# A change to a kernel

A Trainium2 kernel in raw Bass. Each change is traced through the code before it is run; then its result is given, and at the end why.

## The inputs

From the reference program:

~~~python
D_MODEL = 1024
BATCH = 1
SEQ = 1024
DEPTH = 1
GRID_W = 64
HEAD_DIM = 64
D_MIX = D_MODEL
A_HEADS = 8
A_KV_HEADS = 2
B_HEADS = 8
A_WIDTH = A_HEADS * HEAD_DIM
A_KV_WIDTH = A_KV_HEADS * HEAD_DIM
B_WIDTH = B_HEADS * HEAD_DIM
SPLITS = (A_WIDTH, A_KV_WIDTH, A_KV_WIDTH, A_WIDTH, B_WIDTH, B_WIDTH, B_WIDTH, B_WIDTH)
D_IN = sum(SPLITS)
Q_BLOCK = 128
AXIS_DIM = HEAD_DIM // 2
ROPE_PAIRS = AXIS_DIM // 2
ROPE_THETA = 10000.0
NA_KH = 8
NA_KW = 16
NA_COL_BLOCK = 16
NA_BAND = NA_COL_BLOCK + NA_KW
EPS = 1e-6
A_HEAD_DIM = 64
A_WIDTH_2 = A_HEADS * A_HEAD_DIM
DECAY_LORA = 64
ICLR_LORA = 64
DECAY_SCALE = 0.6065306597
GN_EPS = 64e-5
QK_NOPE_DIM = 64
QK_ROPE_DIM = 32
V_HEAD_DIM = 64
Q_LORA_RANK = 256
KV_LORA_RANK = 128
B_WIDTH_2 = B_HEADS * V_HEAD_DIM
NORM_EPS = 1e-6
N_BRANCHES = 2
SHIFT_COLS = 3 * A_WIDTH_2 + DECAY_LORA + ICLR_LORA
IN_COLS = SHIFT_COLS + A_WIDTH_2 + Q_LORA_RANK + KV_LORA_RANK + QK_ROPE_DIM + B_WIDTH_2 + N_BRANCHES * D_MODEL
def setup_inputs(seed=0):
    out = dict(first_inputs(seed))
    for name, value in second_inputs(seed + 1).items():
        if name != "x":
            out[name + "_2"] = value
    return out
def setup_inputs(seed=0):
    import zlib
    import numpy as np
    out = dict(_drawn_inputs(seed))
    spreads = {}
    factors = {'norm_gain': 8.0,
     'q_norm_a': 8.0,
     'k_norm_a': 8.0,
     'na_rpb': 8.0,
     'b_gate_2': 8.0,
     'k_k_2': 49.144,
     'gn_bias_2': 58.593,
     'g_q_2': 8.0,
     'g_kv_2': 7.947,
     'w0_2': 3.376,
     'w_decay_up_2': 6.012,
     'w_iclr_up_2': 2.888,
     'k_a_2': 8.0,
     'gn_gain_2': 8.0}
    for name, (base, spread) in spreads.items():
        noise = np.random.default_rng([zlib.crc32(name.encode()), seed]).standard_normal(out[name].shape)
        drawn = base * np.exp(spread * noise) if base else spread * noise
        out[name] = __import__('jax').numpy.asarray(drawn.astype(out[name].dtype))
    for name, factor in factors.items():
        out[name] = (out[name] * factor).astype(out[name].dtype)
    return out
~~~

## The kernel

This version passes the check below. Parts that the changes do not touch are left out, as marked.

~~~python
from contextlib import ExitStack
import numpy as np
import concourse.bass as bass
from concourse import mybir
F = mybir.dt.float32
R = mybir.dt.float32r
I32 = mybir.dt.int32
ALU = mybir.AluOpType
ACT = mybir.ActivationFunctionType
X = mybir.AxisListType.X
KB = 1024
T = 1024
D = 1024
NT = 8
# ... lines 15 to 60 left out
class Event:
    tables_known = False
    def __init__(self, sem, engine=None, step=1):
        self.sem, self.engine, self.step, self.n, self.at = sem, engine, step, 0, {}
    def up(self, key):
        self.n += self.step
        self.mark(key)
        if self.engine is not None:
            self.engine.last = (self.sem, self.n)
        return self.step
# ... lines 71 to 76 left out
class Engine:
    def __init__(self):
        self.last, self.at = None, {}
    def end(self, phase):
        self.at[phase] = self.last
# ... lines 82 to 91 left out
        self.engine, self.seen = engine, {}
    def wait_ge(self, sem, value):
        if Event.tables_known and value and self.seen.get(id(sem), 0) < value:
            self.seen[id(sem)] = value
            self.engine.wait_ge(sem, value)
# ... lines 97 to 100 left out
def tile128(i):
    return slice(128 * i, 128 * i + 128)
def half512(half):
    return slice(512 * half, 512 * half + 512)
def build(nc, a, out):
    ctx = ExitStack()
    with ctx:
        EVENTS = []
        def event(name, engine=None, step=1):
            EVENTS.append(Event(ctx.enter_context(nc.semaphore(name)), engine, step))
            return EVENTS[-1]
        def landing(name):
            return event("d_" + name, None, 16)
        BASE = nc.sbuf_base + (-nc.sbuf_base) % 32
        count = [0]
        def sb(shape, dt, offset):
            count[0] += 1
            return nc.alloc_sbuf_tensor_at(f"t{count[0]}", shape, dt, offset=BASE + offset)
        PE, ACTE, DVE, POOL = Engine(), Engine(), Engine(), Engine()
        EVERY = (PE, ACTE, DVE, POOL)
        ps_all = ctx.enter_context(nc.psum_tensor("ps", [128, 4096], F))
        banks = [ps_all[:, 512 * i:512 * (i + 1)] for i in range(8)]
        ALL = tuple(range(8))
        HIGH = tuple(range(6))
        where = {}
        def psum(key):
            return banks[where.get(key, 0)]
        RA, RW, RC, RS, W0 = 0, 64 * KB, 104 * KB, 108 * KB, 114 * KB
        AH = sb([128, 8, T], R, RA)
        AL = sb([128, 8, T], R, RA + 32 * KB)
# ... lines 131 to 136 left out
        STAT = sb([128, 512], F, RS + 1024)
# ... lines 138 to 140 left out
        RSM = sb([128, 16], F, RS + 4160)
# ... lines 142 to 224 left out
        YBH = sb([128, 4, T], R, W0 + 32 * KB)
        YBL = sb([128, 4, T], R, W0 + 48 * KB)
        ZT = sb([128, 4, T], F, W0)
        RSB = [sb([128, 128], F, W0 + 64 * KB + 512 * i) for i in range(2)]
        ZTH = sb([128, 4, T], F, W0 + 48 * KB)
        YAH = sb([128, 4, T], R, W0 + 16 * KB)
        YAL = sb([128, 4, T], R, W0 + 64 * KB)
        GA = [sb([128, T], F, W0 + (80 + 4 * i) * KB) for i in range(2)]
        MG = sb([128, 4, T], F, W0)
# ... lines 234 to 241 stand in the diff
        def mask(col, n):
            return bc(cst(col, 64), 1, n)
        def vec(name, k=0):
            return VT[:, VOFF[name] + k:VOFF[name] + k + 1]
        def ch3(t_):
            return t_.rearrange("p (c t) -> p c t", t=64)
        def dram(name, shape):
            return nc.dram_tensor(name, shape, F, kind="Internal").ap()
        band_d = dram("band_bias", [8, 16, 3, 15, 32])
        bias_d = dram("tile_bias", [8, 2, 128, 1152])
        vg_d = dram("values_and_gates", [4, T, 256])
        x2_d = dram("x2_spill", [T, D])
# ... lines 254 to 282 left out
        MERGES = [(br, n + m) for n in (0, 2) for br in (1, 0) for m in range(2)]
        for br, n in MERGES:
            wplan.append(([a[("w_out_a_2", "w_out_b_2")[br]][:, 256 * n:256 * n + 256]], 4, 256))
# ... lines 286 to 293 left out
            return 2 if b == OUT1 + 3 else (b + (b > OUT1 + 3)) % 2
        def wbefore(b):
            return next((x for x in range(b - 1, -1, -1) if wslot(x) == wslot(b)), None)
        def wview(pair, b):
            return pair[wslot(b)][:, 0:wsize(b)].rearrange("p (k c) -> p k c", k=wplan[b][1])
        d_cst, d_gain1, d_gain2, d_w, d_cos, d_sin, d_qg, d_kg, d_vec, d_posi, d_rpb, d_gb = (landing(n) for n in (
            "cst", "gain1", "gain2", "w", "cos", "sin", "qg", "kg", "vec", "posi", "rpb", "gb"))
        d_first = [landing(f"first{p}") for p in range(4)]
        d_band = [landing(f"band{n}") for n in range(2)]
        d_vb = [landing(f"vb{b}") for b in range(4)]
# ... lines 304 to 310 stand in the diff
        d_za = [landing(f"za{n}") for n in range(2)]
        d_y = [landing(f"y{n}") for n in range(2)]
        d_ga = [landing(f"ga{n}") for n in range(2)]
        d_ya = [landing(f"ya{n}") for n in range(4)]
        def by(engine, *those):
            return [event(n, engine) for n in those]
        dense_mm, tile_tr, vec_tr, head_tr, score_mm, prob_tr, value_mm = by(
            PE, "dense_mm", "tile_tr", "vec_tr", "head_tr", "score_mm", "prob_tr", "value_mm")
        prep_mm, turn_tr, gram_mm, inv_mm, plan_mm, chain_mm, norm_mm, lat_tr = by(
            PE, "prep_mm", "turn_tr", "gram_mm", "inv_mm", "plan_mm", "chain_mm", "norm_mm", "lat_tr")
        w_hi, square, tile_hi, qkv_out, rope_sq, gate_a, split_hi, head_q, prob, prob_hi, value_t = by(
            ACTE, "w_hi", "square", "tile_hi", "qkv_out", "rope_sq", "gate_a", "split_hi", "head_q", "prob", "prob_hi", "value_t")
        qk_hi, v_out, g_out, dense_out, prep_a, inv_a, plan_a, norm_a, lat_a, merge_a = by(
            ACTE, "qk_hi", "v_out", "g_out", "dense_out", "prep_a", "inv_a", "plan_a", "norm_a", "lat_a", "merge_a")
        w_lo_v, norm_v, tile_lo, rope_v, gain_v, split_lo, head_k, top, prob_lo, attn_v, pos_v, vec_v, band_hi = by(
            DVE, "w_lo_v", "norm_v", "tile_lo", "rope_v", "gain_v", "split_lo", "head_k", "top", "prob_lo", "attn_v", "pos_v", "vec_v", "band_hi")
        qk_lo, mixed_v, resid_v, prep_v, gram_v, inv_v, plan_v, chain_v, norm2_v, lat_v, merge_v = by(
            DVE, "qk_lo", "mixed_v", "resid_v", "prep_v", "gram_v", "inv_v", "plan_v", "chain_v", "norm2_v", "lat_v", "merge_v")
        half_p, w_lo, power_p, rope_p, zero_p, prep_p, lat_p, band_lo = by(
            POOL, "half_p", "w_lo", "power_p", "rope_p", "zero_p", "prep_p", "lat_p", "band_lo")
        EARLY = (0, 1, 2, 3, OUT1 - 1, OUT1, OUT1 + 1, UKV - 1, *range(UKV + 2 + len(MERGES), len(wplan) - 1))
        class Weights:
            def __init__(self, fetch=None, part=None, left=None):
                self.b, self.ready, self.coming, self.ticks = -1, 0, None, [0, 0]
                self.fetch, self.part, self.left = fetch, part, left
# ... lines 336 to 341 left out
            def split(self, rest):
# ... lines 343 to 345 left out
                for p in range(m, wlast(n) + 1 if rest and not n else m + 1):
                    if self.part:
                        self.part(n, p)
# ... lines 349 to 351 left out
                elif rest:
# ... lines 353 to 371 left out
            def leave(self, *others):
                for b in (*others, self.b):
                    if self.left:
                        self.left(b)
                if self.ready == self.b + 1:
                    self.split(True)
# ... lines 378 to 490 left out
        def pe_program(e, w):
# ... lines 492 to 499 left out
            def bank(key, choice, *emptied):
                rot[0] += 1
                return bank_at(key, choice[rot[0] % len(choice)], *emptied)
# ... lines 503 to 510 left out
            def product(dst, lefts, rights, key, ready=None):
# ... lines 512 to 519 left out
                m.then_inc(dense_mm.sem, dense_mm.up(key))
# ... lines 521 to 952 left out
            def late():
                for _ in range(LANDED + 8):
                    yield
                for g in range(2):
                    for k in range(3):
# ... lines 958 to 961 left out
                        m.then_inc(lat_tr.sem, lat_tr.up(("ct", k, g)))
# ... lines 963 to 974 left out
            def keys(j, half):
                ps = bank(("km", j, half), ALL, (lat_v, ("km", j, half)), (lat_a, ("km", j, half)))
                w.wait_ge(*lat_a["ct", 2, half])
                w.wait_ge(*lat_v["ct", 2, half])
# ... lines 979 to 981 left out
            for half in range(2):
# ... lines 983 to 986 left out
                m.then_inc(lat_tr.sem, lat_tr.up(("kr", half)))
# ... lines 988 to 995 left out
            for i in range(NT):
                for g in range(2):
                    ps = bank(("qn", i, g), ALL, (lat_a, ("qn", i, g)))
                    w.wait_ge(*lat_a["ct", 1, i // 4])
                    w.wait_ge(*lat_v["ct", 1, i // 4])
# ... lines 1001 to 1008 left out
            def latent_scores(n):
# ... lines 1010 to 1017 left out
                w.wait_ge(*lat_v["kr", 1])
                if h:
                    w.wait_ge(*d_kr["all"])
# ... lines 1021 to 1065 left out
            PE.end("latent")
            for x, (br, n) in enumerate(MERGES):
                hi, lo = enter()
                wt.ahead()
                acts = ((YAH, YAL), (YBH, YBL))[br]
                for c in range(2):
                    for half in range(2):
                        key = ("mg", x, c, half)
                        ps = bank(key, ALL, (merge_v, (x, c, half, "gate")))
                        def ready(k):
                            if br:
                                w.wait_ge(*lat_a["yb", k, half])
                                w.wait_ge(*(lat_v if (k, half) == (3, 0) else lat_p)["yb", k, half])
                            else:
                                w.wait_ge(*merge_a["ya", k])
                                w.wait_ge(*merge_v["ya", k])
                        by_columns(ps, c, half, hi, lo, 4, key, acts, ready)
                wt.leave()
            PE.end("merged")
# ... lines 1085 to 1091 stand in the diff
                    by_tokens(ps[:, 0:256], i, hi, lo, 8, ("wo", n, i), ready=ready)
                wt.leave()
        def act_program(e, w):
            def first_weights(p):
                o = slice(512 * p, 512 * p + 512)
                w.wait_ge(*d_first[p]["all"])
                e.activation(WHI[0][:, o], WST[:, o], ACT.Copy).then_inc(w_hi.sem, w_hi.up((0, p)))
            def part(b, p):
                if b == 0:
                    return
                o = slice(512 * p, min(512 * p + 512, wsize(b)))
                w.wait_ge(*d_w[b])
                if wbefore(b) is not None:
                    w.wait_ge(*dense_mm["block", wbefore(b)])
                if wslot(b) == 2:
                    for q in EVERY:
                        w.wait_ge(*q["attention b"])
                e.activation(WHI[wslot(b)][:, o], WST[:, o], ACT.Copy).then_inc(w_hi.sem, w_hi.up((b, p)))
            wt = Weights(part=part)
            def tile_part(phase, i, g):
                key = (phase, i, g)
                w.wait_ge(*tile_tr[key])
                e.activation(AH[:, 4 * g:4 * g + 4, tile128(i)], psum(key).rearrange("p (k c) -> p k c", c=128), ACT.Copy).then_inc(
# ... lines 1115 to 1118 left out
            def norm_square(phase, i, src, junk, c0):
                w.wait_ge(*ACTE.last or (None, 0))
                e.activation(junk, src, ACT.Square, accum_out=STAT[:, c0 + i:c0 + i + 1]).then_inc(square.sem, square.up((phase, i)))
            w.wait_ge(*d_x[0]["in"])
            norm_square("x", 0, XS[0][:, :], JUNK[:, :], 0)
# ... lines 1124 to 1126 left out
            def rope_squares(i, n):
# ... lines 1128 to 1132 left out
                e.activation(TMP[:, 256:256 + 64 * heads], QKV[:, i, c0:c0 + 64 * heads], ACT.Square).then_inc(rope_sq.sem, rope_sq.up((i, n)))
            for n in range(3):
                wt.enter()
                c0 = (512, 0, 256)[n]
                for i in range(NT):
                    if n == 0:
                        for m in (1, 2) if i == 0 else (i + 2,):
                            if m < NT:
                                w.wait_ge(*d_x[m]["in"])
                                norm_square("x", m, XS[m][:, :], JUNK[:, :], 0)
# ... lines 1143 to 1147 left out
                    w.wait_ge(*dense_mm["qkv", n, i])
                    e.activation(QKV[:, i, c0:c0 + 256], psum(("qkv", n, i))[:, 0:256], ACT.Copy).then_inc(qkv_out.sem, qkv_out.up((n, i)))
# ... lines 1150 to 1153 left out
            def split_queries(kv, i):
# ... lines 1155 to 1157 left out
                e.activation(QS[:, :, 0, :].bitcast(R), QKV[:, i, 256 * kv:256 * kv + 256].rearrange("p (h c) -> p h c", c=64), ACT.Copy).then_inc(
                    split_hi.sem, split_hi.up(("q", kv, i)))
            def split_keys(kv, i):
# ... lines 1161 to 1163 left out
                e.activation(KS[:, 0:2, :].bitcast(R), bc(QKV[:, i, 512 + 64 * kv:576 + 64 * kv], 1, 2), ACT.Copy).then_inc(
                    split_hi.sem, split_hi.up(("k", kv, i)))
            def head_queries(kv, i):
# ... lines 1167 to 1169 left out
                e.activation(QT[:, :, tile128(i)], psum(("q", kv, i)).rearrange("p (h c) -> p h c", c=128), ACT.Copy).then_inc(
                    head_q.sem, head_q.up((kv, i)))
            for n in range(2):
                wt.enter()
                for i in range(6 if n else NT):
                    wt.tick(12)
                    w.wait_ge(*dense_mm["ga", n, i])
                    if (n, i) == (0, 0):
                        for k in range(NT):
                            w.wait_ge(*norm_v["x", k])
# ... lines 1180 to 1200 left out
            for n in range(-1, 64 + 5):
                i, step = n // 4, n % 4
                if n >= 8 and step == 0:
# ... lines 1204 to 1206 left out
                    e.activation(GTA[:, :], psum(("ot", i - 2))[:, 256:512], ACT.Copy).then_inc(value_t.sem, value_t.up(i - 2))
                if 0 <= n < 64:
# ... lines 1209 to 1212 left out
                    e.activation(kept[:, 0:4, tile], psum(("t", n, 0)).rearrange("p (k c) -> p k c", c=128), ACT.Copy).then_inc(prob_hi.sem, prob_hi.up((n, 0)))
                if n + 1 < 64:
# ... lines 1215 to 1218 left out
                    e.activation(PB[z % 2][:, :], ps_all[:, 1024 * (z % 2):1024 * (z % 2) + 1024], ACT.Exp, bias=NMX[:, z % 16:z % 16 + 1],
                                 scale=1.0, accum_out=RSM[:, z % 16:z % 16 + 1]).then_inc(prob.sem, prob.up(z))
                if n < 1:
                    t = n + 7
                    wt.tick(12)
                    w.wait_ge(*dense_mm["ga", 1, t])
# ... lines 1225 to 1236 left out
            def values_and_gates(p, i):
                z = 8 * p + i
                wt.tick(12)
                w.wait_ge(*dense_mm["vg", p, i])
                if z > 3:
                    w.wait_ge(*d_vgs[z % 4][z - 4])
                e.activation(VGS[z % 4][:, 0:128], psum(("vg", p, i))[:, 0:128], ACT.Copy, scale=0.5).then_inc(v_out.sem, v_out.up((p, i)))
# ... lines 1244 to 1246 left out
            def band_prob(m, s):
                c = (2 * m + s) % 16
                w.wait_ge(*top[m, s])
                e.activation(PBN[m % 3][s][:, :], PBN[m % 3][s][:, :], ACT.Exp, bias=NMX[:, c:c + 1], scale=1.0, accum_out=RSM[:, c:c + 1]).then_inc(
                    prob.sem, prob.up((m, s)))
            def band_turned(m):
                for s in range(2):
                    w.wait_ge(*prob_tr[m, s])
                    e.activation(PBN[m % 3][s][:, :], psum(("t", m, s))[:, 0:384], ACT.Copy).then_inc(prob_hi.sem, prob_hi.up((m, s)))
            def band_value(m):
# ... lines 1257 to 1259 left out
                e.activation(GTT[m % 2][:, :], psum(("ot", m))[:, 128:256], ACT.Copy).then_inc(value_t.sem, value_t.up(m))
            def mixed_part(i):
                w.wait_ge(*attn_v[15, "out"])
                w.wait_ge(*dense_mm["q", 3, 1])
                e.activation(AH[:, 0:4, tile128(i)], QKV[:, i, 0:512].rearrange("p (k c) -> p k c", c=128), ACT.Copy).then_inc(tile_hi.sem, tile_hi.up(("m", i)))
            def band_part(p, r):
                w.wait_ge(*attn_v[B_Z + 8 * p + 4 * r + 3, "out"])
                w.wait_ge(*dense_mm["q", 3, 1])
                e.activation(by_band(AH[:, 4 + p, half512(r)]), banded(MIXT[:, p, half512(r)]), ACT.Copy).then_inc(tile_hi.sem, tile_hi.up(("b", p, r)))
# ... lines 1269 to 1272 left out
            for p in range(4):
                wt.enter()
                for x, (what, half) in enumerate(QK):
                    wt.tick(24)
                    w.wait_ge(*dense_mm[what, p, half])
                    if what == "q":
                        e.activation(banded(QH[:, half512(half)]), by_band(psum(("band", what, p, half))), ACT.Copy).then_inc(
                            qk_hi.sem, qk_hi.up((what, p, half)))
                    else:
                        e.activation(KH[:, half512(half)], psum(("band", what, p, half)), ACT.Copy, scale=0.125).then_inc(qk_hi.sem, qk_hi.up((what, p, half)))
# ... lines 1283 to 1357 left out
            def unit(il, u):
# ... lines 1359 to 1378 left out
                e.activation(E2[:, :], KK[:, :], ACT.Square).then_inc(prep_a.sem, prep_a.up((u, "kk2")))
# ... lines 1380 to 1392 left out
                def turn(name):
                    w.wait_ge(*turn_tr[u, name])
                    pv = psum((u, ("turn", name)))[:, 0:TU].rearrange("p (m c) -> p m c", c=128)
                    if name == "a":
                        e.activation(ZA_[:, 0:MP, 0:64], pv[:, :, 0:64], ACT.Copy)
                        e.activation(ZA_[:, MP:2 * MP, 0:64], pv[:, :, 64:128], ACT.Copy).then_inc(prep_a.sem, prep_a.up((u, "turn", "a")))
                    else:
                        e.activation({"b": S.BHN, "k": S.KHN, "v": S.VNN}[name][:, :, :], pv, ACT.Copy).then_inc(prep_a.sem, prep_a.up((u, "turn", name)))
# ... lines 1401 to 1412 left out
                def blocks_out(key, dst):
                    w.wait_ge(*inv_mm[u, key])
                    pv = psum((u, key))[:, 0:64 * CU_].rearrange("p (x c) -> p x c", x=CU_)
                    e.activation(dst, pv, ACT.Copy).then_inc(inv_a.sem, inv_a.up((u, key)))
# ... lines 1417 to 1434 left out
                for q in range(2):
                    pq = slice(64 * q, 64 * q + 64)
                    e.activation(S.BF[pq, :, 64 * q:64 * q + 64], pv[pq], ACT.Copy).then_inc(inv_a.sem, inv_a.up((u, "f", q)))
# ... lines 1438 to 1440 left out
                for name, dst in (("mt", None), ("g", S.GS), ("q", None), ("y", S.YL)):
                    if dst is not None:
                        w.wait_ge(*plan_mm[u, name])
                        for q in range(2):
                            pv = psum((u, (name, q)))[:, 0:64 * MP].rearrange("p (m c) -> p m c", c=64)
                            o = dst[:, :, :].rearrange("p (m q) c -> p m q c", q=2)[:, :, q, :]
                            e.activation(o, pv, ACT.Copy).then_inc(plan_a.sem, plan_a.up((u, name, q)))
# ... lines 1448 to 1460 left out
                e.activation(E1[:, :], S.YT[:, :], ACT.Square).then_inc(norm_a.sem, norm_a.up((u, "yc2")))
# ... lines 1462 to 1464 left out
            def late():
                for _ in range(LANDED):
                    yield
                for x in range(4):
                    w.wait_ge(*d_cn[x // 2]["all"])
                    two = slice(2 * x, 2 * x + 2)
                    e.activation(SQC[:, two, :], CN[:, two, 0:384], ACT.Square).then_inc(lat_a.sem, lat_a.up(("sq", x)))
# ... lines 1472 to 1474 left out
                for g in range(2):
                    for k in range(3):
                        w.wait_ge(*lat_tr["ct", k, g])
                        e.activation(CTH[:, k, half512(g)], psum(("ct", k, g)), ACT.Identity, scale=vec("g_q", k) if k < 2 else vec("g_kv")).then_inc(
                            lat_a.sem, lat_a.up(("ct", k, g)))
# ... lines 1480 to 1500 left out
            def keys(j, half):
                w.wait_ge(*dense_mm["km", j, half])
                w.wait_ge(*lat_v["km", j, half])
                e.activation(KTM[0:64, 2 * j + 1, half512(half)], psum(("km", j, half))[64:128, :], ACT.Copy).then_inc(lat_a.sem, lat_a.up(("km", j, half)))
            for j, half in KEYS_FIRST:
                keys(j, half)
            def turn_queries(i):
                w.wait_ge(*lat_tr["qt", i, 1])
                e.activation(QTM[:, 4:8, tile128(i)], psum(("qt", i, 1))[0:96, :].rearrange("p (h c) -> p h c", c=128), ACT.Copy).then_inc(
                    lat_a.sem, lat_a.up(("qt", i, 1)))
            wt.enter()
            for i in range(NT):
                for g in range(2):
                    w.wait_ge(*dense_mm["qn", i, g])
                    if i > 1:
                        w.wait_ge(*lat_tr["qt", i - 2, 1])
                    e.activation(QN[i % 2][:, 384 * g:384 * g + 384], psum(("qn", i, g))[:, 0:384], ACT.Copy, scale=96.0 ** -0.5).then_inc(
# ... lines 1518 to 1528 left out
            def latent_products(tiles):
                for i in tiles:
                    w.wait_ge(*dense_mm["vn", i])
                    e.activation(VN[:, i, :], psum(("vn", i)), ACT.Copy, scale=0.5).then_inc(lat_a.sem, lat_a.up(("vn", i)))
            def split_outputs(k, half):
                w.wait_ge(*attn_v["latent", 8 * k + 7 - half])
                e.activation(YBH[:, k, half512(half)], ZT[:, k, half512(half)], ACT.Copy).then_inc(lat_a.sem, lat_a.up(("yb", k, half)))
            def spread_sums(x):
# ... lines 1537 to 1540 left out
                e.activation(RSB[x % 2].rearrange("p (s c) -> p s c", s=2), bc(RIN[:, c:c + 3:2], 2, 64), ACT.Copy).then_inc(lat_a.sem, lat_a.up(("sums", x)))
            for n in range(64 + 5):
                if m_valued(n + 1) is not None:
                    spread_sums(m_valued(n + 1))
                if 2 <= n < 66:
# ... lines 1546 to 1551 left out
                    e.activation(pt[:, 512 * half:wd], psum(("t", z, half))[:, 0:wd - 512 * half], ACT.Copy).then_inc(prob_hi.sem, prob_hi.up((z, half)))
                if n == 0:
                    latent_products(range(2))
                if n < 64:
# ... lines 1556 to 1560 left out
                    e.activation(p, ps_all[:, 512 * b0:512 * b0 + wd], ACT.Exp, bias=NMX[:, z % 16:z % 16 + 1], scale=1.0,
                                 accum_out=RSM[:, z % 16:z % 16 + 1]).then_inc(prob.sem, prob.up(z))
# ... lines 1563 to 1566 left out
                elif n == 13:
                    wt.fetch_next()
                    wt.split(True)
                if n in (3, 11, 27, 43):
                    k = (n + 5) // 16
                    w.wait_ge(*d_zt["all"])
                    e.activation(ZTH[:, k, :], ZT[:, k, :], ACT.Tanh, scale=0.5).then_inc(lat_a.sem, lat_a.up(("zt", k)))
                elif n > 16 and n % 16 in (3, 4):
                    split_outputs(n // 16 - 1, 4 - n % 16)
            ACTE.end("latent")
            for q in EVERY:
                w.wait_ge(*q["latent"])
            w.wait_ge(*vec_v["vec"])
            for x, (br, n) in enumerate(MERGES):
                wt.enter()
                wt.ahead()
                for c in range(2):
                    u = 2 * x + c
                    ct = 2 * n + c
                    w.wait_ge(*d_ga[u % 2][u])
                    e.activation(GA[u % 2][:, :], GA[u % 2][:, :], ACT.Sigmoid, bias=vec("b_gate", 8 * br + ct)).then_inc(merge_a.sem, merge_a.up(("gate", u)))
                    if x < 2:
                        j = 2 * x + c
                        w.wait_ge(*d_ya[j]["in"])
                        e.activation(YAH[:, j, :], YAL[:, j, :].bitcast(F), ACT.Copy).then_inc(merge_a.sem, merge_a.up(("ya", j)))
                    for half in range(2):
                        wt.tick(12)
                        if br == 0:
# ... lines 1595 to 1612 stand in the diff
            def first_weights(p):
                o = slice(512 * p, 512 * p + 512)
                w.wait_ge(*w_hi[0, p])
                e.tensor_tensor(WLO[0][:, o], WST[:, o], WHI[0][:, o].bitcast(F), ALU.subtract).then_inc(w_lo_v.sem, w_lo_v.up(p))
            def mean_square(phase, i, c0):
                w.wait_ge(*square[phase, i])
                e.tensor_scalar(STAT[:, c0 + 8 + i:c0 + 9 + i], STAT[:, c0 + i:c0 + i + 1], 1.0 / D, 1e-6, ALU.mult, ALU.add).then_inc(
                    norm_v.sem, norm_v.up(("ms", phase, i)))
            def normed(phase, i, src, dst, gain, c0, key):
                w.wait_ge(*power_p[phase, i])
                e.scalar_tensor_tensor(out=dst, in0=src, scalar=STAT[:, c0 + 16 + i:c0 + 17 + i], in1=gain, op0=ALU.mult, op1=ALU.mult).then_inc(
                    norm_v.sem, norm_v.up(key))
            def tile_rest_part(phase, i, g):
                key = (phase, i, g)
                w.wait_ge(*tile_hi[key])
                e.tensor_tensor(AL[:, 4 * g:4 * g + 4, tile128(i)], psum(key).rearrange("p (k c) -> p k c", c=128),
                                AH[:, 4 * g:4 * g + 4, tile128(i)].bitcast(F), ALU.subtract).then_inc(tile_lo.sem, tile_lo.up(key))
# ... lines 1630 to 1632 left out
            def first_norm(i):
                mean_square("x", i, 0)
                w.wait_ge(*d_gain1["all"])
                normed("x", i, XS[i][:, :], XS[i][:, :], GAIN1[:, :], 0, ("x", i))
            def rope_stat(n, j0):
                return STAT[:, j0 + 64 + 32 * n:j0 + 64 + 32 * n + 8 * HEADS[n][1]]
            def rope_sum(i, n):
                heads = HEADS[n][1]
                w.wait_ge(*rope_sq[i, n])
                e.tensor_reduce(rope_stat(n, 0)[:, heads * i:heads * i + heads], TMP[:, 256:256 + 64 * heads].rearrange("p (h c) -> p h c", c=64),
                                X, ALU.add).then_inc(rope_v.sem, rope_v.up(("sum", (i, n))))
            def rope_mean(n):
                w.wait_ge(*rope_v["sum", (NT - 1, n)])
                e.tensor_scalar(rope_stat(n, 96), rope_stat(n, 0), 1.0 / 64, 1e-6, ALU.mult, ALU.add).then_inc(rope_v.sem, rope_v.up(("mean", n)))
            def rope(i, n):
# ... lines 1648 to 1652 left out
                w.wait_ge(*power_p["rope", n])
# ... lines 1654 to 1700 left out
            def split_queries(kv, i):
                w.wait_ge(*split_hi["q", kv, i])
                e.tensor_tensor(QS[:, :, 1, :], QKV[:, i, 256 * kv:256 * kv + 256].rearrange("p (h c) -> p h c", c=64), QS[:, :, 0, :],
                                ALU.subtract).then_inc(split_lo.sem, split_lo.up(("q", kv, i)))
            def split_keys(kv, i):
                w.wait_ge(*split_hi["k", kv, i])
                e.tensor_tensor(KS[:, 2:4, :], bc(QKV[:, i, 512 + 64 * kv:576 + 64 * kv], 1, 2), KS[:, 0:2, :], ALU.subtract).then_inc(
# ... lines 1708 to 1731 left out
            def maximum(src, z, key=None):
                e.tensor_reduce(NMX[:, z % 16:z % 16 + 1], src, X, ALU.max, negate=True).then_inc(top.sem, top.up(key or z))
# ... lines 1734 to 1820 left out
            def band_first(p, r):
                w.wait_ge(*attn_v[B_Z + 8 * p + 4 * r + 3, "out"])
                w.wait_ge(*dense_mm["q", 3, 1])
                e.tensor_copy(by_band(AH[:, 4 + p, half512(r)]), banded(MIXT[:, p, half512(r)])).then_inc(band_hi.sem, band_hi.up((p, r)))
            def band_part(p, r):
                w.wait_ge(*tile_hi["b", p, r])
                w.wait_ge(*attn_v[B_Z + 8 * p + 4 * r + 3, "out"])
                e.tensor_tensor(by_band(AL[:, 4 + p, half512(r)]), banded(MIXT[:, p, half512(r)]), by_band(AH[:, 4 + p, half512(r)]).bitcast(F), ALU.subtract).then_inc(
# ... lines 1829 to 1962 left out
            def unit(il, u):
# ... lines 1964 to 1985 left out
                    i.then_inc(norm2_v.sem, norm2_v.up((u, key, "mean")))
# ... lines 1987 to 2137 left out
                e.tensor_tensor(YT[:, :], YT[:, :], psum((u, "center"))[:, 0:TU], ALU.subtract).then_inc(*normal("yc"))
# ... lines 2139 to 2154 left out
            def late():
# ... lines 2156 to 2159 left out
                for x in range(4):
                    two = slice(2 * x, 2 * x + 2)
                    w.wait_ge(*lat_a["sq", x])
                    for s, cols in ((0, slice(0, 256)), (1, slice(256, 384))):
                        e.tensor_reduce(s_in[:, s, two], SQC[:, two, cols], X, ALU.add).then_inc(*latent(("sum", x, s)))
# ... lines 2165 to 2167 left out
                for s, width in ((0, 256), (1, 128)):
                    e.tensor_scalar(s_ms[:, s, :], s_in[:, s, :], 1.0 / width, 1e-6, ALU.mult, ALU.add).then_inc(*latent(("ms", s)))
# ... lines 2170 to 2174 left out
                w.wait_ge(*power_p["latent"])
                for g in range(2):
                    for i in range(4 * g, 4 * g + 4):
                        e.tensor_scalar(CN[:, i, 0:256], CN[:, i, 0:256], STAT[:, 96 + 2 * i:97 + 2 * i], None, ALU.mult).then_inc(*latent(("cq", i)))
                        e.tensor_scalar(CN[:, i, 256:384], CN[:, i, 256:384], STAT[:, 97 + 2 * i:98 + 2 * i], None, ALU.mult).then_inc(*latent(("cn", i)))
                    yield
                for g in range(2):
                    for k in range(3):
                        w.wait_ge(*lat_a["ct", k, g])
                        e.scalar_tensor_tensor(out=CTL[:, k, half512(g)], in0=psum(("ct", k, g)), scalar=vec("g_q", k) if k < 2 else vec("g_kv"),
                                               in1=CTH[:, k, half512(g)].bitcast(F), op0=ALU.mult, op1=ALU.subtract).then_inc(*latent(("ct", k, g)))
# ... lines 2186 to 2209 left out
            def keys(j, half):
                w.wait_ge(*dense_mm["km", j, half])
                e.tensor_copy(KTM[0:64, 2 * j, half512(half)], psum(("km", j, half))[0:64, :]).then_inc(*latent(("km", j, half)))
            for j, half in KEYS_FIRST:
                keys(j, half)
            for half in range(2):
                w.wait_ge(*lat_tr["kr", half])
                e.tensor_copy(KTM[64:96, 0, half512(half)], psum(("kr", half))[0:32, :]).then_inc(*latent(("kr", half)))
# ... lines 2218 to 2230 left out
            DVE.end("latent queries")
            for m in range(3):
                w.wait_ge(*d_stage[m]["all"])
            for q in EVERY:
# ... lines 2235 to 2238 left out
            def half_gate(k):
                w.wait_ge(*lat_a["zt", k])
# ... lines 2241 to 2271 left out
                    maximum(ps, z)
                if n > 2 and n % 4 in (3, 0) and n < 65:
                    latent_sums((n - 3) // 4 * 2 + (n - 3) % 4)
                if n in (4, 13, 29, 45):
                    half_gate((n + 3) // 16)
            w.wait_ge(*lat_a["yb", 3, 0])
            e.tensor_tensor(YBL[:, 3, half512(0)], ZT[:, 3, half512(0)], YBH[:, 3, half512(0)].bitcast(F), ALU.subtract).then_inc(*latent(("yb", 3, 0)))
            DVE.end("latent")
            for q in EVERY:
# ... lines 2281 to 2286 stand in the diff
                for c in range(2):
                    u, ct, g = 2 * x + c, 2 * n + c, 2 * (n % 2) + c
                    z = u % 2
                    if x < 2:
                        j = 2 * x + c
                        w.wait_ge(*merge_a["ya", j])
                        e.tensor_tensor(YAL[:, j, :], YAL[:, j, :].bitcast(F), YAH[:, j, :].bitcast(F), ALU.subtract).then_inc(*merged(("ya", j)))
                    for half in range(2):
                        hs = half512(half)
                        w.wait_ge(*dense_mm["mg", x, c, half])
                        w.wait_ge(*merge_a["gate", u])
                        if br:
                            if n >= 2:
                                w.wait_ge(*merge_v["m", 3, 1])
                            e.tensor_tensor(MG[:, g, hs], psum(("mg", x, c, half)), GA[z][:, hs], ALU.mult).then_inc(*merged((x, c, half, "gate")))
                        else:
                            if (n, c) != (0, 0):
                                w.wait_ge(*merge_a["m", ct - 1, half])
                                w.wait_ge(*merge_v["m", ct - 1, half])
# ... lines 2306 to 2327 stand in the diff
            e.dma_start(GAIN1[:, :], a["norm_gain"][0].partition_broadcast(128)).then_inc(d_gain1.sem, d_gain1.up("all"))
            e.memset(HALF[:, :], -0.5).then_inc(half_p.sem, half_p.up("all"))
            def part(b, p):
                if b == 0 and p != 1:
                    return
                o = slice(512 * p, min(512 * p + 512, wsize(b)))
                w.wait_ge(*w_hi[b, p])
                if wbefore(b) is not None:
                    w.wait_ge(*dense_mm["block", wbefore(b)])
                if wslot(b) == 2:
                    for q in EVERY:
                        w.wait_ge(*q["attention b"])
                e.tensor_tensor(WLO[wslot(b)][:, o], WST[:, o], WHI[wslot(b)][:, o].bitcast(F), ALU.subtract).then_inc(w_lo.sem, w_lo.up((b, p)))
            wt = Weights(part=part)
            def power(dst, src, n, key):
                w.wait_ge(*half_p["all"])
                e.tensor_tensor(dst, src, HALF[:, 0:n], ALU.pow).then_inc(power_p.sem, power_p.up(key))
            def norm_power(phase, i, c0):
                w.wait_ge(*norm_v["ms", phase, i])
                power(STAT[:, c0 + 16 + i:c0 + 17 + i], STAT[:, c0 + 8 + i:c0 + 9 + i], 1, (phase, i))
# ... lines 2348 to 2355 left out
            def turn_table(what, m):
# ... lines 2357 to 2361 left out
                else:
                    w.wait_ge(*d_sin["all"])
                    for f in range(2):
                        for x in range(2):
                            o = slice(32 * x + 16 * f, 32 * x + 16 * f + 16)
# ... lines 2367 to 2370 left out
            for n in range(3):
# ... lines 2372 to 2384 left out
                w.wait_ge(*rope_v["mean", n])
# ... lines 2386 to 2415 left out
            for n in range(NT):
                w.wait_ge(*tile_hi["m", n])
                w.wait_ge(*attn_v[15, "out"])
                e.tensor_tensor(AL[:, 0:4, tile128(n)], QKV[:, n, 0:512].rearrange("p (k c) -> p k c", c=128), AH[:, 0:4, tile128(n)].bitcast(F),
                                ALU.subtract).then_inc(band_lo.sem, band_lo.up(("m", n)))
                if n < len(MIXED):
                    p, r = MIXED[n]
                    w.wait_ge(*band_hi[p, r])
                    e.tensor_tensor(by_band(AL[:, 4 + p, half512(r)]), banded(MIXT[:, p, half512(r)]), by_band(AH[:, 4 + p, half512(r)]).bitcast(F),
                                    ALU.subtract).then_inc(band_lo.sem, band_lo.up(("b", p, r)))
# ... lines 2426 to 2457 left out
            def unit(il, u):
# ... lines 2459 to 2466 left out
                def spread(key, c0, spread_before):
                    w.wait_ge(*norm2_v[u, key, "mean"])
# ... lines 2469 to 2471 left out
                    w.wait_ge(*power_p[u, key])
                    e.tensor_copy(S.HX[:, :, :], bc(STAT[:, c0 + 8:c0 + 8 + CU_], 2, 64)).then_inc(prep_p.sem, prep_p.up((u, key, "spread")))
# ... lines 2474 to 2531 left out
            def late():
                for _ in range(LANDED + 5):
                    yield
                w.wait_ge(*lat_v["ms", 1])
                power(STAT[:, 96:112], STAT[:, 80:96], 16, "latent")
            il = Interleave(dense, unit, late)
            il.need("f", 12)
            for q in EVERY:
# ... lines 2540 to 2550 left out
            POOL.end("recurrence")
            for q in EVERY:
                w.wait_ge(*q["recurrence"])
            il.rest()
            POOL.end("latent ready")
            for q in EVERY:
# ... lines 2557 to 2560 left out
            POOL.end("latent queries")
            for q in EVERY:
# ... lines 2563 to 2566 left out
            for k in range(4):
                for half in (1, 0) if k < 3 else (1,):
                    w.wait_ge(*lat_a["yb", k, half])
                    e.tensor_tensor(YBL[:, k, half512(half)], ZT[:, k, half512(half)], YBH[:, k, half512(half)].bitcast(F), ALU.subtract).then_inc(
                        lat_p.sem, lat_p.up(("yb", k, half)))
            POOL.end("latent")
            for q in EVERY:
                w.wait_ge(*q["latent"])
            for x in range(len(MERGES)):
                wt.enter()
                wt.ahead()
# ... lines 2578 to 2584 stand in the diff
                    wt.tick(12)
                    if n == 3:
                        norm_power("out", i, 24)
                wt.leave()
        def sp_program(e, w):
            def fetch(b):
                src, kt, width = wplan[b]
                if b:
                    w.wait_ge(*w_hi[b - 1, wlast(b - 1)])
                    w.wait_ge(*w_lo[b - 1, wlast(b - 1) if b > 1 else 1])
# ... lines 2595 to 2599 left out
                            d_first[p].sem, d_first[p].up("all"))
                elif b == UKV:
# ... lines 2602 to 2610 left out
            def tile_load(dst, src, i, key):
                e.dma_start(dst, src).then_inc(d_x[i].sem, d_x[i].up(key))
            tile_load(XS[0][:, :], xv[0], 0, "in")
            wt.fetch_next()
            for i in range(1, NT):
                tile_load(XS[i][:, :], xv[i], i, "in")
            e.dma_start(COS[:, :, :], a["consts"][:, C_COS:C_COS + 512].rearrange("p (i c) -> p i c", c=64)).then_inc(d_cos.sem, d_cos.up("all"))
            e.dma_start(SIN[:, :, :], a["consts"][:, C_SIN:C_SIN + 512].rearrange("p (i c) -> p i c", c=64)).then_inc(d_sin.sem, d_sin.up("all"))
            e.dma_start(GT[:, 0:64], a["q_norm_a"][0].partition_broadcast(128)).then_inc(d_qg.sem, d_qg.up("all"))
            e.dma_start(GT[:, 64:128], a["k_norm_a"][0].partition_broadcast(128)).then_inc(d_kg.sem, d_kg.up("all"))
# ... lines 2621 to 2723 left out
            e.dma_start(FG[:, :], a["final_norm_gain"].partition_broadcast(128)).then_inc(d_fg.sem, d_fg.up("all"))
            e.dma_start(GAIN2[:, :], a["g_pre_2"].partition_broadcast(128)).then_inc(d_gain2.sem, d_gain2.up("all"))
# ... lines 2726 to 2733 left out
            for i in range(NT):
                wt.tick(24)
                w.wait_ge(*norm_v["final", i])
# ... lines 2737 to 2808 left out
                        d_cn[g].sem, d_cn[g].up("all"))
# ... lines 2810 to 2812 left out
            for q in EVERY:
# ... lines 2814 to 2816 left out
            e.dma_start(RST[:, :], a["consts"][:, C_RST:C_RST + 512]).then_inc(d_rst.sem, d_rst.up("all"))
            e.dma_start(LW[0:64, :], a["w_decay_up_2"]).then_inc(d_lw.sem, d_lw.up("w"))
            e.dma_start(LW[64:128, :], a["w_iclr_up_2"]).then_inc(d_lw.sem, d_lw.up("all"))
# ... lines 2820 to 2826 left out
            for q in EVERY:
# ... lines 2828 to 2832 left out
            for q in EVERY:
# ... lines 2834 to 2836 left out
            w.wait_ge(*lat_v["kr", 1])
            e.dma_start(KTM[64:96, 1:8, :], bc(KTM[64:96, 0, :], 1, 7)).then_inc(d_kr.sem, d_kr.up("all"))
            wt.enter()
            for q in EVERY:
# ... lines 2841 to 2845 left out
            e.dma_start(ZT[:, :, :], zb_d.rearrange("k p t -> p k t")).then_inc(d_zt.sem, d_zt.up("all"))
# ... lines 2847 to 2849 left out
            for q in EVERY:
                w.wait_ge(*q["latent"])
            gate_tiles = [8 * br + 2 * n + c for br, n in MERGES for c in range(2)]
            def load_output_gate(u):
                if u < len(gate_tiles):
                    w.wait_ge(*stored("g", gate_tiles[u]))
                    if u > 1:
                        w.wait_ge(*merge_v[(u - 2) // 2, u % 2, 1, "gate"])
                    e.dma_start(GA[u % 2][:, :], zg_d[4 + gate_tiles[u]]).then_inc(d_ga[u % 2].sem, d_ga[u % 2].up(u))
            load_output_gate(0)
# ... lines 2860 to 2865 stand in the diff
                for c in range(2):
                    for _ in range(2):
# ... lines 2868 to 2876 stand in the diff
                wt.enter()
# ... lines 2878 to 2888 stand in the diff
            program(Counting(), Waits(Counting()))
        for s in EVENTS:
            s.n = 0
        for q in EVERY:
            q.last = None
        Event.tables_known = True
        block = ctx.enter_context(nc.Block())
        @block.sync
        def _(e):
# ... lines 2898 to 2910 left out
_INS = ["x", "norm_gain", "w_in", "q_norm_a", "k_norm_a", "na_rpb", "w_out", "final_norm_gain", "positions_2", "g_pre_2",
        "w_in_2", "b_gate_2", "mu_shift_2", "w0_2", "w_decay_up_2", "a0_2", "w_iclr_up_2", "k_k_2", "k_a_2", "r_k_2",
        "gn_gain_2", "gn_bias_2", "w_out_a_2", "g_q_2", "w_uq_2", "g_kv_2", "w_ukv_2", "w_out_b_2", "w_o_2", "g_post_2"]
def kernel(**inputs):
# ... lines 2915 to 2925 left out
    out = nc.dram_tensor("out_0", (1, T, D), F, kind="ExternalOutput").ap()
# ... lines 2927 to 2929 left out
~~~

## The check

Each version is built for the chip and then run in the instruction-level simulator with its race detector on. The run must end, and the outputs must be finite and agree with the reference within bounds. A version can fail by a data race, a semaphore race, a deadlock, NaN or inf, wrong values, a read of memory that it has not written, or a refusal by the build. The simulator fills memory that was never written with NaN and refuses most reads of bytes that still belong to an earlier tile.

## Change 1, to the kernel above

~~~diff
--- before.py
+++ after.py
@@ -234,8 +234,8 @@
         M2 = [sb([128, 512], F, W0 + (88 + 2 * i) * KB) for i in range(2)]
         OT = sb([128, 8, D], F, W0 + 16 * KB)
         X2 = sb([128, 8, D], F, W0 + 48 * KB)
-        GP = sb([128, D], F, W0)
-        JK4 = sb([128, D], F, W0 + 8 * KB)
+        GP = sb([128, D], F, RC)
+        JK4 = sb([128, 256], F, W0 + 92 * KB)
         def cst(col, n):
             return CST[:, col:col + n]
         ident = cst(C_ID, 128)
@@ -304,7 +304,7 @@
         d_x = [landing(f"x{i}") for i in range(NT)]
         d_bias = [landing(f"bias{r}") for r in range(2)]
         d_vgs = [landing(f"vgs{n}") for n in range(4)]
-        d_fg, d_rst, d_lw, d_kr, d_zt, d_gp = (landing(n) for n in ("fg", "rst", "lw", "kr", "zt", "gp"))
+        d_fg, d_rst, d_lw, d_kr, d_zt, d_gp, d_last = (landing(n) for n in ("fg", "rst", "lw", "kr", "zt", "gp", "last"))
         d_cn = [landing(f"cn{n}") for n in range(2)]
         d_stage = [landing(f"stage{i}") for i in range(3)]
         d_f = [[landing(f"{m}{n}") for m in ("fr", "fk", "fv")] for n in range(2)]
@@ -1085,7 +1085,7 @@
             for n in range(4):
                 hi, lo = enter()
                 for i in range(NT):
-                    ps = bank(("wo", n, i), ALL, (merge_a, ("wo", n, i)))
+                    ps = bank(("wo", n, i), ALL, (merge_v, ("wo", n, i)), (square, ("wo", n, i)))
                     def ready(k):
                         w.wait_ge(*merge_a["m", k, i // 4])
                         w.wait_ge(*merge_v["m", k, i // 4])
@@ -1595,18 +1595,14 @@
                             w.wait_ge(*merge_v[x, c, half, "sum"])
                             e.activation(AH[:, ct, half512(half)], M2[half][:, :], ACT.Copy).then_inc(merge_a.sem, merge_a.up(("m", ct, half)))
                 wt.leave()
-            ACTE.end("merged")
-            for q in EVERY:
-                w.wait_ge(*q["merged"])
             for n in range(4):
                 wt.enter()
                 for i in range(NT):
                     wt.tick(12)
                     w.wait_ge(*dense_mm["wo", n, i])
-                    e.activation(OT[:, i, 256 * n:256 * n + 256], psum(("wo", n, i))[:, 0:256], ACT.Copy).then_inc(merge_a.sem, merge_a.up(("wo", n, i)))
-                    if n == 3:
-                        w.wait_ge(*ACTE.last)
-                        norm_square("out", i, OT[:, i, :], JK4[:, :], 24)
+                    w.wait_ge(*ACTE.last)
+                    e.activation(JK4[:, :], psum(("wo", n, i))[:, 0:256], ACT.Square, accum_out=STAT[:, 64 + 4 * i + n:65 + 4 * i + n]).then_inc(
+                        square.sem, square.up(("wo", n, i)))
                 wt.leave()
         def dve_program(e, w):
             wt = Weights()
@@ -2281,6 +2277,10 @@
                 w.wait_ge(*q["latent"])
             def merged(key):
                 return merge_v.sem, merge_v.up(key)
+            def merged_rest(ct, half):
+                hs = half512(half)
+                w.wait_ge(*merge_a["m", ct, half])
+                e.tensor_tensor(AL[:, ct, hs], M2[half][:, :], AH[:, ct, hs].bitcast(F), ALU.subtract).then_inc(*merged(("m", ct, half)))
             for x, (br, n) in enumerate(MERGES):
                 wt.enter()
                 wt.ahead()
@@ -2306,22 +2306,36 @@
                             e.tensor_tensor(M2[half][:, :], psum(("mg", x, c, half)), GA[z][:, hs], ALU.mult).then_inc(*merged((x, c, half, "gate")))
                             w.wait_ge(*merge_v[x, c, half, "gate"])
                             e.tensor_tensor(M2[half][:, :], M2[half][:, :], MG[:, g, hs], ALU.add).then_inc(*merged((x, c, half, "sum")))
-                            w.wait_ge(*merge_a["m", ct, half])
-                            e.tensor_tensor(AL[:, ct, hs], M2[half][:, :], AH[:, ct, hs].bitcast(F), ALU.subtract).then_inc(*merged(("m", ct, half)))
-                wt.leave()
-            DVE.end("merged")
-            for q in EVERY:
-                w.wait_ge(*q["merged"])
+                            if half:
+                                merged_rest(ct, 0)
+                            elif c:
+                                merged_rest(ct - 1, 1)
+                if br == 0:
+                    merged_rest(2 * n + 1, 1)
+                wt.leave()
+            w.wait_ge(*d_gp["all"])
             for n in range(4):
                 wt.enter()
                 for i in range(NT):
+                    o = OT[:, i, 256 * n:256 * n + 256]
+                    w.wait_ge(*square["wo", n, i])
+                    total, mean = STAT[:, 24 + i:25 + i], STAT[:, 32 + i:33 + i]
                     if n == 3:
-                        mean_square("out", i, 24)
-                        w.wait_ge(*d_gp["all"])
-                        normed("out", i, OT[:, i, :], OT[:, i, :], GP[:, :], 24, ("out", i))
-                        w.wait_ge(*norm_v["out", i])
+                        w.wait_ge(*norm_v["three mean", i])
+                        e.scalar_tensor_tensor(out=mean, in0=STAT[:, 67 + 4 * i:68 + 4 * i], scalar=1.0 / D, in1=total, op0=ALU.mult, op1=ALU.add).then_inc(
+                            norm_v.sem, norm_v.up(("ms", "out", i)))
+                    e.tensor_tensor(o, psum(("wo", n, i))[:, 0:256], GP[:, 256 * n:256 * n + 256], ALU.mult).then_inc(*merged(("wo", n, i)))
+                    if n == 2:
+                        e.tensor_reduce(total, STAT[:, 64 + 4 * i:67 + 4 * i], X, ALU.add).then_inc(norm_v.sem, norm_v.up(("three", i)))
+                        w.wait_ge(*norm_v["three", i])
+                        e.tensor_scalar(total, total, 1.0 / D, 1e-6, ALU.mult, ALU.add).then_inc(norm_v.sem, norm_v.up(("three mean", i)))
+                    elif n == 3:
                         w.wait_ge(*d_x[i]["x2"])
-                        e.tensor_tensor(OT[:, i, :], OT[:, i, :], X2[:, i, :], ALU.add).then_inc(*merged(("out", i)))
+                        w.wait_ge(*merge_v["wo", 3, i])
+                        w.wait_ge(*power_p["out", i])
+                        for part in (slice(0, D),) if i < NT - 1 else (half512(0), half512(1)):
+                            e.scalar_tensor_tensor(out=OT[:, i, part], in0=OT[:, i, part], scalar=STAT[:, 40 + i:41 + i], in1=X2[:, i, part],
+                                                   op0=ALU.mult, op1=ALU.add).then_inc(*merged(("out", i, part.stop)))
                 wt.leave()
         def pool_program(e, w):
             e.dma_start(CST[:, :], a["consts"][:, 0:C_END]).then_inc(d_cst.sem, d_cst.up("all"))
@@ -2578,7 +2592,6 @@
                 for _ in range(4):
                     wt.tick(12)
                 wt.leave()
-            POOL.end("merged")
             for n in range(4):
                 wt.enter()
                 for i in range(NT):
@@ -2860,6 +2873,7 @@
             load_output_gate(1)
             for j in range(4):
                 e.dma_start(YAL[:, j, :].bitcast(F), y_d[j]).then_inc(d_ya[j].sem, d_ya[j].up("in"))
+            e.dma_start(GP[:, :], a["g_post_2"].partition_broadcast(128)).then_inc(d_gp.sem, d_gp.up("all"))
             for x in range(len(MERGES)):
                 wt.enter()
                 wt.ahead()
@@ -2868,9 +2882,7 @@
                         wt.tick(12)
                     load_output_gate(2 * x + c + 2)
                 wt.leave()
-            for q in EVERY:
-                w.wait_ge(*q["merged"])
-            e.dma_start(GP[:, :], a["g_post_2"].partition_broadcast(128)).then_inc(d_gp.sem, d_gp.up("all"))
+            w.wait_ge(*PE["merged"])
             for i in range(NT):
                 tile_load(X2[:, i, :], x2_d[tile128(i), :], i, "x2")
             for n in range(4):
@@ -2878,11 +2890,18 @@
                 for i in range(NT):
                     wt.tick(12)
                     if n == 3:
-                        w.wait_ge(*merge_v["out", i])
-                        tile_load(out[0, tile128(i), :], OT[:, i, :], i, "out")
+                        if i < NT - 1:
+                            w.wait_ge(*merge_v["out", i, D])
+                            tile_load(out[0, tile128(i), :], OT[:, i, :], i, "out")
+                        else:
+                            w.wait_ge(*merge_v["out", i, 512])
+                            tile_load(out[0, tile128(i), 0:512], OT[:, i, 0:512], i, "out")
+                            w.wait_ge(*merge_v["out", i, D])
+                            e.dma_start(out[0, tile128(i), 512:D], OT[:, i, 512:D]).then_inc(d_last.sem, d_last.up("out"))
                 wt.leave()
             for i in range(NT):
                 w.wait_ge(*d_x[i]["out"])
+            w.wait_ge(*d_last["out"])
         programs = (pe_program, act_program, dve_program, pool_program, sp_program)
         Event.tables_known = False
         for program in programs:
~~~

### Trace

1. Hunks in order.
 - `GP` moves from W0 to RC; `JK4` shrinks to 256 columns and moves to W0+92 KB.
 - `d_last` is a new landing semaphore.
 - PE: the "wo" banks are now emptied by `merge_v` and `square`, where `merge_a` did it.
 - ACT: the "merged" barrier goes. The copy into `OT` becomes a Square from PSUM with `accum_out` in `STAT` 64..95.
 - DVE: `merged_rest` defers the `AL` write, the barrier goes, and the "wo" loop is rewritten.
 - POOL: `end("merged")` goes.
 - SP: `GP` loads before the merges, the wait on all engines becomes a wait on PE, and the last output tile is stored in two halves.

2. Addresses. RC is 104 KB and RS is 108 KB; `GP` takes 1024*4 = 4096 bytes and ends exactly at RS. `M2` covers W0+88 to W0+92 KB. `JK4` covers W0+92 to W0+93 KB, so its end is 207 KB = 211968 bytes above BASE. The usable 208 KB (the Trainium skill, SBUF) is 212992 bytes, so 1024 bytes remain for BASE. The value of `nc.sbuf_base` is not printed, so a refusal over space cannot be derived.

3. Does the early `GP` load overwrite something live at RC? The owner of RC is in left-out lines. SP issues the load after `for q in EVERY: w.wait_ge(*q["latent"])`, so everything used up to the end of the latent phase is ordered before it. After that the printed merges read `vec("b_gate", ...)`, and the output norm reads `HALF`; the placements of `VT` and `HALF` are left out. No printed line puts either in RC. `STAT` starts at RS+1024 and `RSM` at RS+4160, both outside.

4. Deferred `AL` writes, first br=0 block, x=2, n=0. c=0 half 0: gate and sum into `M2[0]`, with no rest. c=0 half 1: sum into `M2[1]`, then `merged_rest(0, 0)`. c=1 half 0: the wait on `merge_v["m", 0, 0]` is met by the previous trip; after the sum comes `merged_rest(0, 1)`. c=1 half 1: it waits for `merge_v["m", 0, 1]`, just issued; then `merged_rest(1, 0)`. The block ends with `merged_rest(1, 1)`.

5. Next blocks. x=3, n=1, c=0 half 0 needs ("m", 1, 0) and half 1 needs ("m", 1, 1); both were issued in x=2. x=4 has br=1, n=2 and waits for `merge_v["m", 3, 1]`, issued at the end of x=3. x=7, n=3 ends with `merged_rest(7, 1)`, so all sixteen ("m", ct, half) keys exist. No DVE wait names a later DVE instruction.

6. Could ACT and DVE wait in a circle? ACT's copy of ("m", ct, half) needs only the "sum" of that half, which DVE issues before the matching rest. At c=1, DVE needs gate u, which ACT reaches after ("m", ct-1, 1); that copy needs the c=0 half 1 sum, already issued. The chain always goes backwards in both programs.

7. `OT` spans W0+16 to W0+48 KB, over `YAH` and `YBH`. With the barrier gone, can DVE write it while PE still reads? The first write follows `w.wait_ge(*square["wo", n, i])`; that Square follows `dense_mm["wo", 0, 0]`. The TensorE page of the Trainium skill states that matmuls start and complete in program order, so all merge matmuls have finished. ACT's `YAH` writes were waited for by PE and DVE through `merge_a["ya", k]`. That hazard is covered.

8. `X2` spans W0+48 to W0+80 KB, over `YBL` and `YAL`. SP now waits only for `PE["merged"]`. PE waited for `merge_v["ya", k]` (DVE's in-place write) and `merge_a["ya", k]` (ACT's read) before its br=0 products, and for `lat_p`/`lat_v` before br=1. Those accesses are therefore ordered before the load. `GA` at W0+80 and `M2` at W0+88 lie above it, so slower ACT and DVE work there is untouched.

9. `AH` and `AL` for the output product: PE's `ready(k)` waits for both `merge_a["m", k, i // 4]` and `merge_v["m", k, i // 4]`, so the barrier was not needed here. PE and POOL show no wait on "merged", and all readers of `POOL["merged"]` are removed.

10. PSUM. For ("wo", n, i), ACT reads the bank, then DVE reads it after `square`, so the two never overlap. PE's reuse names both `(merge_v, ("wo", n, i))` and `(square, ("wo", n, i))`; both keys are raised, once each per (n, i). Merge banks still in use are named by `(merge_v, (x, c, half, "gate"))`. DVE's multiply has one PSUM input and an SBUF `GP`, which is legal.

11. `JK4` is rewritten by each Square. `w.wait_ge(*ACTE.last)` precedes it; if a tick issued a weight copy, the last event is that copy, and the ScalarE queue is strict FIFO by the PSUM page, so the earlier Square is done too.

12. Statistics, tile i=0. Squares fill `STAT` 64, 65, 66, 67 for n=0..3. At n=2 DVE sums 64:67 into 24, waits for "three", and makes total/1024 + 1e-6. At n=3 it waits for "three mean" and writes column 32 = STAT[67]/1024 + total. For i=7 the last column is 64+28+3 = 95. Columns 64..95 were `s_in` and `s_ms` of the latent phase, whose end ACT awaited. Does `accum_out` add to old bytes? `RSM[:, z % 16]` is reused over 64 scores in the passing code, so it overwrites.

13. POOL's `norm_power("out", i, 24)` waits for ("ms", "out", i) and writes column 40+i. DVE awaits `power_p["out", i]`, its own `merge_v["wo", 3, i]`, and `d_x[i]["x2"]`. The result is (o*gp)*rstd + x2, the same formula reordered. `d_gp["all"]` is awaited before the first use of `GP`.

14. Stores. Tiles 0..6 raise ("out", i, 1024). Tile 7 raises 512 and then 1024, because the slice stops are 512 and 1024. SP waits on exactly those keys; the second half lands on `d_last`, awaited at the end. No two in-flight DMAs share a count.

15. Weighing. No race, cycle or wrong value follows from the printed lines. The riskiest access is the `X2` load after the narrower wait, closed by `w.wait_ge(*PE["merged"])` together with PE's waits in `ready`. What stays open is the unseen owner of RC and the 1 KB left above `JK4`. The forecast is a pass.

Verdict before the run: it passes the check (chance of passing: 86 in 100).

### Result

The version passed the check. It also gave the right result on a Trainium2 chip.

## Why change 1 passed

A near version failed with a data race:

~~~text
PsumBankConflict: PSUM bank conflict (core 0): Activation READ(ps) and the earlier DVE READ(ps) both use PSUM bank 3, partitions 0-31, and nothing orders them: the earlier instruction is DVE instruction #2136 and engine Activation is only synchronized with DVE instructions through #2134.
Prior Instruction I-6597 : DVE TensorTensor wait:S[dense_mm]>=275 out=[dt.float32@t213_261_set:[[8192, 128], [1, 256]]] in=[dt.float32@ps_set+1536:[[4096, 128], [1, 256]], dt.float32@t215_263_set:[[1024, 128], [1, 256]]] op=AluOpType.mult  update:S[merge_v]++1
[cut]
~~~

From that version to this one:

~~~diff
--- before.py
+++ after.py
@@ -2319,17 +2319,16 @@
                 for i in range(NT):
                     o = OT[:, i, 256 * n:256 * n + 256]
-                    w.wait_ge(*dense_mm["wo", n, i])
+                    w.wait_ge(*square["wo", n, i])
+                    total, mean = STAT[:, 24 + i:25 + i], STAT[:, 32 + i:33 + i]
+                    if n == 3:
+                        w.wait_ge(*norm_v["three mean", i])
+                        e.scalar_tensor_tensor(out=mean, in0=STAT[:, 67 + 4 * i:68 + 4 * i], scalar=1.0 / D, in1=total, op0=ALU.mult, op1=ALU.add).then_inc(
+                            norm_v.sem, norm_v.up(("ms", "out", i)))
                     e.tensor_tensor(o, psum(("wo", n, i))[:, 0:256], GP[:, 256 * n:256 * n + 256], ALU.mult).then_inc(*merged(("wo", n, i)))
-                    total, mean = STAT[:, 24 + i:25 + i], STAT[:, 32 + i:33 + i]
                     if n == 2:
-                        w.wait_ge(*square["wo", 2, i])
                         e.tensor_reduce(total, STAT[:, 64 + 4 * i:67 + 4 * i], X, ALU.add).then_inc(norm_v.sem, norm_v.up(("three", i)))
                         w.wait_ge(*norm_v["three", i])
                         e.tensor_scalar(total, total, 1.0 / D, 1e-6, ALU.mult, ALU.add).then_inc(norm_v.sem, norm_v.up(("three mean", i)))
                     elif n == 3:
-                        w.wait_ge(*norm_v["three mean", i])
-                        w.wait_ge(*square["wo", 3, i])
-                        e.scalar_tensor_tensor(out=mean, in0=STAT[:, 67 + 4 * i:68 + 4 * i], scalar=1.0 / D, in1=total, op0=ALU.mult, op1=ALU.add).then_inc(
-                            norm_v.sem, norm_v.up(("ms", "out", i)))
                         w.wait_ge(*d_x[i]["x2"])
                         w.wait_ge(*merge_v["wo", 3, i])
~~~

Two engines now read each "wo" bank: ACT's `ACT.Square` with `accum_out`, and DVE's multiply by `GP[:, 256 * n:256 * n + 256]`. This is where the change could most easily have broken. The PSUM page says any two of TensorE, ScalarE and VectorE on one bank and quadrant at once collide, reads against reads included, and the message enforces the same rule.

The line `w.wait_ge(*square["wo", n, i])`, placed before the multiply for every n, puts the DVE read after the Square. PE's reuse of the bank names both `(merge_v, ("wo", n, i))` and `(square, ("wo", n, i))`.

The near version waited there only for `dense_mm["wo", n, i]`, the same event that releases ACT, and took its `square` wait after the multiply and only at n == 2 and n == 3. Its message names the pair: an Activation READ and a DVE READ of bank 3. The prior DVE `mult` waits on `dense_mm` >= 275 and reads `ps_set+1536` (1536/512 = 3) and a 1024-wide operand, matching `GP`. Activation was synchronized only through DVE #2134, before #2136. The moved wait removes exactly that.

The trace in hindsight. The forecast was right. Step 10 decided it: "ACT reads the bank, then DVE reads it after `square`" is the order that the near version lacked, though step 15 ranked the `X2` load as riskier. Step 11 takes completion of an earlier Square from ScalarE's FIFO, which is an inference.

Steps 2, 3 and 12 touch unprinted matter: the value of `nc.sbuf_base`, the owner of RC, and the places of `s_in` and `s_ms`. The simulator run settles that the layout builds and that the `GP` load at RC raises no fault there; the chip result was right in its own run.

To carry over. When a change makes a second engine read the same PSUM bank, check that one read waits for the other on every trip, not only that both wait for the matmul, because two reads also collide.
